# A change to a kernel

A Trainium2 kernel in Tile. Each change is traced through the code before it is run; then its result is given, and at the end why.

## The inputs

From the reference program:

~~~python
D_MODEL = 1024
BATCH = 1
SEQ = 512
DEPTH = 1
CHUNK = 64
M_HEADS = 4
M_HEAD_DIM = 256
M_WIDTH = M_HEADS * M_HEAD_DIM
SB_HEADS = 8
SB_HEAD_DIM = 128
SB_WIDTH = SB_HEADS * SB_HEAD_DIM
CONV_WIDTH = 4
Q_BLOCK = 128
N_BRANCH = 2
EPS = 1e-6
SPLIT_SIZES = (M_WIDTH, M_WIDTH, M_WIDTH,
               M_HEADS, M_HEADS,
               M_WIDTH, M_WIDTH,
               SB_WIDTH, SB_WIDTH, SB_WIDTH,
               SB_WIDTH,
               N_BRANCH * D_MODEL)
IN_COLS = 5 * M_WIDTH + 2 * M_HEADS + 4 * SB_WIDTH + N_BRANCH * D_MODEL
kernel_name = "hybrid_mlstm_stickbreaking_gated_merge"
_drawn_inputs = setup_inputs
def setup_inputs(seed: int = 0) -> dict:
    key = jax.random.key(seed)
    ks = jax.random.split(key, 13)
    f32 = jnp.float32
    x = jax.random.normal(ks[0], (BATCH, SEQ, D_MODEL), f32)
    norm_w = 1.0 + 0.02 * jax.random.normal(ks[1], (D_MODEL,), f32)
    w_in = jax.random.normal(ks[2], (D_MODEL, IN_COLS), f32) * D_MODEL ** -0.5
    b_in = 0.02 * jax.random.normal(ks[3], (IN_COLS,), f32)
    f_start = 3 * M_WIDTH + M_HEADS
    b_in = b_in.at[f_start:f_start + M_HEADS].add(jnp.linspace(3.0, 6.0, M_HEADS, dtype=f32))
    conv_w = jax.random.normal(ks[4], (CONV_WIDTH, 2 * M_WIDTH), f32) * CONV_WIDTH ** -0.5
    conv_b = 0.02 * jax.random.normal(ks[5], (2 * M_WIDTH,), f32)
    mlstm_norm_w = 1.0 + 0.02 * jax.random.normal(ks[6], (M_WIDTH,), f32)
    sb_q_norm_w = 1.0 + 0.02 * jax.random.normal(ks[7], (SB_HEAD_DIM,), f32)
    sb_k_norm_w = 1.0 + 0.02 * jax.random.normal(ks[8], (SB_HEAD_DIM,), f32)
    w_proj_m = jax.random.normal(ks[9], (M_WIDTH, D_MODEL), f32) * M_WIDTH ** -0.5
    w_proj_s = jax.random.normal(ks[10], (SB_WIDTH, D_MODEL), f32) * SB_WIDTH ** -0.5
    w_out = jax.random.normal(ks[11], (D_MODEL, D_MODEL), f32) * D_MODEL ** -0.5
    return {"x": x, "norm_w": norm_w, "w_in": w_in, "b_in": b_in,
            "conv_w": conv_w, "conv_b": conv_b, "mlstm_norm_w": mlstm_norm_w,
            "sb_q_norm_w": sb_q_norm_w, "sb_k_norm_w": sb_k_norm_w,
            "w_proj_m": w_proj_m, "w_proj_s": w_proj_s, "w_out": w_out}
def setup_inputs(seed=0):
    import zlib
    import numpy as np
    out = dict(_drawn_inputs(seed))
    spreads = {}
    factors = {'norm_w': 5.746,
     'conv_b': 8.0,
     'mlstm_norm_w': 8.0,
     'sb_q_norm_w': 8.0,
     'sb_k_norm_w': 8.0}
    for name, (base, spread) in spreads.items():
        noise = np.random.default_rng([zlib.crc32(name.encode()), seed]).standard_normal(out[name].shape)
        drawn = base * np.exp(spread * noise) if base else spread * noise
        out[name] = __import__('jax').numpy.asarray(drawn.astype(out[name].dtype))
    for name, factor in factors.items():
        out[name] = (out[name] * factor).astype(out[name].dtype)
    return out
~~~

## The kernel

This version passes the check below. Parts that the changes do not touch are left out, as marked.

~~~python
from contextlib import ExitStack
import concourse.bass as bass
import concourse.tile as tile
from concourse import mybir
from concourse._compat import with_exitstack
from concourse.masks import make_identity
F32 = mybir.dt.float32
FR = mybir.dt.float32r
BF = mybir.dt.bfloat16
AF = mybir.ActivationFunctionType
OP = mybir.AluOpType
D = 1024
T = 512
KT = 8
TB = 4
NQK = 18
# ... lines 17 to 31 stand in the diff
    ctx: ExitStack,
    tc: tile.TileContext,
    x: bass.AP,
    norm_w: bass.AP,
    w_in: bass.AP,
# ... lines 37 to 42 left out
    w_proj_m: bass.AP,
# ... lines 44 to 46 left out
):
    nc = tc.nc
    xf = x.flatten_outer_dims()
    of = out.flatten_outer_dims()
    def pool(name, bufs=1, **k):
# ... lines 52 to 54 left out
    sp = pool("sp")
    mp = pool("mp")
# ... lines 57 to 64 left out
    def blk(tag, dt=F32, shape=(512,), name=None, p=128):
        where = mp if tag in MISC else sp
        return where.tile([p] + list(shape), dt, name=name or tag, tag=tag, bufs=BUFS[tag])
    def two(tag, dt=F32, name=None):
        t = blk(tag, dt, (2, 512), name=name)
        return t[:, 0, :], t[:, 1, :]
    def dense_ps():
        return psd.tile([128, 512], F32, name="dps", tag="dps")
    def att_ps():
        return psa.tile([128, 512], F32, name="aps", tag="aps")
    def mm3(ps, ah, al, bh, bl, first, last):
        nc.tensor.matmul(ps, ah, bh, start=first, stop=False)
        nc.tensor.matmul(ps, ah, bl, start=False, stop=False)
        nc.tensor.matmul(ps, al, bh, start=False, stop=last)
    def split(src, hi, lo):
        nc.scalar.activation(hi, src, AF.Copy)
        nc.vector.tensor_tensor(lo, src, hi.bitcast(F32), op=OP.subtract)
    class Unit:
        def __init__(self, src, c0, rows=None):
            if rows is None:
                self.ap = src[:, c0:c0 + 128].rearrange("(k p) c -> p k c", p=128)
                self.shape = [KT, 128]
            else:
                self.ap = src[rows:rows + 256, c0:c0 + 512].rearrange("(k p) c -> p k c", p=128)
                self.shape = [2, 512]
            self.slow = None
# ... lines 91 to 95 left out
        def split(self):
            self.wh = blk("wh", FR, self.shape)
            self.wl = blk("wl", FR, self.shape)
            if self.by_dma:
                nc.scalar.activation(self.wh, self.st, AF.Copy)
                nc.scalar.activation(self.wl, self.st, AF.Copy, scale=-1.0)
                nc.gpsimd.dma_start(out=self.wl, in_=self.st, accum_op=OP.add)
            else:
                split(self.st, self.wh, self.wl)
    units = []
    def chan_group(src, c0, n, mov, evac, slow=None):
        for ct in range(n // 128):
            u = Unit(src, c0 + 128 * ct)
            def mm(half, u=u, ct=ct):
                if half == 0:
                    u.ps = dense_ps()
                for k in range(4 * half, 4 * half + 4):
                    mh, ml = mov(k)
                    mm3(u.ps, u.wh[:, k, :], u.wl[:, k, :], mh, ml, k == 0, k == KT - 1)
            u.mm = mm
            u.evac = lambda u=u, ct=ct: evac(ct, u.ps)
            u.slow = slow
            units.append(u)
    def tok_group(src, c0, sta, evac, first=False, b0=None, row=None):
        ps = [None] * TB
        n0 = len(units)
        def evacs(ps):
            rest = None
            for tb in range(TB):
                then = evac(tb, ps[tb])
# ... lines 126 to 130 left out
        if row is not None:
            later.setdefault(n0 + (0 if first else 2), []).append(lambda: row.append(bias_row(b0)))
        if first:
            for tb in range(TB):
                u = Unit(src, c0, 256 * tb)
                u.evac = lambda tb=tb: evac(tb, f_ps[tb])
                units.append(u)
            return
        for g in range(4):
            u = Unit(src, c0, 256 * g)
            def mm(half, u=u, g=g):
                for tb in (2 * half, 2 * half + 1):
                    if g == 0:
                        ps[tb] = dense_ps()
                    for i in range(2):
                        k = 2 * g + i
                        sh, sl = sta(k, tb)
                        mm3(ps[tb], sh, sl, u.wh[:, i, :], u.wl[:, i, :], k == 0, k == KT - 1)
            u.mm = mm
            u.heavy = g == 3
            u.evac = (lambda: evacs(ps)) if g == 3 else (lambda: None)
            units.append(u)
    def h_mov(k):
        return hh[:, k, :], hl[:, k, :]
# ... lines 155 to 161 stand in the diff
    x_t = []
    def load_x(tb):
        xt = sp.tile([128, D], F32, name="x", tag="A", bufs=4)
        n = D // 2 if tb == 0 else D
        for c in range(0, D, n):
            nc.sync.dma_start(xt[:, c:c + n], xf[tb * 128:(tb + 1) * 128, c:c + n])
        x_t.append(xt)
# ... lines 169 to 171 left out
    def rows(dst, lo, src, n):
        nc.sync.dma_start(dst[lo:lo + n, :], src.rearrange("(r p) -> r p", p=128))
    rows(v_rows, 0, norm_w, 8)
# ... lines 175 to 241 left out
    def x_tp(tb, g):
        tp = x_ps[tb, g] = att_ps()
        for j in range(4):
            kt = g * 4 + j
# ... lines 246 to 280 left out
    done = set()
    class SbSet:
        def __init__(self, s):
# ... lines 284 to 286 left out
            self.v = [None] * TB
            self.tz = {}
            self.count = {"q": 0, "k": 0, "v": 0}
        def z_group(self, dst=None):
            def evac(ct, ps):
                sg = blk("tmp")
                b = bias(32 + 4 * self.s + ct)
                nc.scalar.activation(sg, ps, AF.Sigmoid, bias=b)
                t = sg if dst is not None else blk("y", name="ys")
                nc.vector.scalar_tensor_tensor(t, ps, b, sg, op0=OP.add, op1=OP.mult)
                if dst is None:
                    y_s[4 * self.s + ct] = t
                else:
                    nc.sync.dma_start(dst[128 * ct:128 * ct + 128, :], t)
            chan_group(w_in, C_SZ + 512 * self.s, 512, h_mov, evac)
        def qk_group(self, name, c0):
            row = []
            half = []
            def evac(tb, ps):
                if tb % 2 == 0:
# ... lines 307 to 318 stand in the diff
            rr = tiny.tile([128, 8], F32, name="r" + name, bufs=8 if name == "q" else 4)
            r = rr[:, 0:4]
            junk = blk("om", BF, (128,), name="sqj")
            for h in range(4):
# ... lines 323 to 326 left out
            last = self.count[name] == TB
            if name == "q":
                rn = rr[:, 4:8]
                nc.gpsimd.tensor_scalar(rn, r, -1.0, None, op0=OP.mult)
# ... lines 331 to 333 left out
            else:
                def scale():
                    for h in range(4):
                        hs = slice(h * 128, (h + 1) * 128)
                        nc.vector.tensor_scalar(t[:, hs], t[:, hs], r[:, h:h + 1], None, op0=OP.mult)
# ... lines 339 to 354 stand in the diff
            for tb in range(TB):
                nc.vector.transpose(ty.rearrange("p b h n j -> p h b n j")[:, :, :, tb, :],
                                    self.raw[name][tb][:, 256 * g:256 * g + 256].rearrange("p (h b j) -> p h b j", h=2, j=32))
            def move():
                park = dp.tile([128, 1024], F32, name="t_d", tag="t_d", bufs=4)
                nc.sync.dma_start(park, ty.rearrange("p b h n j -> p (b h n j)"))
                def back():
                    tz = blk("qk", F32, (4, 256), name="tz")
                    self.tz[name, g] = tz
                    for b in range(4):
                        nc.sync.dma_start(tz[32 * b:32 * b + 32],
# ... lines 366 to 375 stand in the diff
            vl = blk("vl", FR)
            nc.scalar.activation(vh, t, AF.Copy)
            nc.vector.tensor_tensor(vl, t, vh.bitcast(F32), op=OP.subtract)
            self.v[tb] = (vh, vl)
            self.count["v"] += 1
            if self.count["v"] == TB:
                done.add(("v", self.s))
        def head(self, h):
            hs = slice(h * 128, (h + 1) * 128)
            tr = []
            for name in ("q", "k"):
                th, tl = own = two("qk", FR, name=name + "tt")
                tp = self.tz[name, h // 2].rearrange("p a (h i j) -> p h i a j", h=2, j=32)[:, h % 2]
                th, tl = [x.rearrange("p (i a j) -> p i a j", a=4, j=32) for x in own]
                split(tp, th, tl)
                tr.append(own)
            yield
            (qh, ql), (kh, kl) = tr
            a_all = sp.tile([128, 1280], F32, name="a_all", tag="A", bufs=4)
# ... lines 395 to 413 left out
            def chain(i):
                n = (i + 1) * 128
                om, be = oms[i], a_t[i]
                back = om[:, 0:n][:, ::-1]
# ... lines 418 to 448 left out
            park = dp.tile([4, 32, 4, 320], F32, name="a_d", tag="a_d", bufs=3)
# ... lines 450 to 459 left out
            def turn(js):
                n0, n1 = slot[js[0], js[0]], slot[TB - 1, js[-1]] + 1
                at = (n1 - n0) * 128
                ah, al = blk("y", FR, name="ath"), blk("y", FR, name="atl")
                split(az[:, :, n0:n1, :].rearrange("p b i j -> p i b j"),
                      *[x[:, 0:at].rearrange("p (i b j) -> p i b j", b=4, j=32) for x in (ah, al)])
                for j in js:
                    o, n = (slot[j, j] - n0) * 128, T - j * 128
                    a_parts[j] = ah[:, o:o + n], al[:, o:o + n]
# ... lines 469 to 483 left out
    NH = 4
    i_d, f_d, c_d, m_d, b_d, rb_d = [dp.tile([NH, T], F32, name=n)
# ... lines 486 to 495 left out
    def gates_prep():
        wg = wg_t[0]
        for c in range(2):
            src = gst[:, :, 4 * c:4 * c + 4]
# ... lines 500 to 502 left out
    def gates():
        def row(name, p=4):
            return blk("tmp", name=name, p=p)
        wg = wg_t[0]
        ps = att_ps()
# ... lines 508 to 517 left out
        defer(1, store)
    def by_token(dst, src):
        for j in range(TB):
            nc.sync.dma_start(dst[:, 4 * j:4 * j + 4], src[:, j * 128:(j + 1) * 128].rearrange("h p -> p h"))
    def gates_scan():
        def col(name):
            return tiny.tile([128, 16], F32, name=name, bufs=1)
        f, u, w, p = col("gf"), col("gu"), col("gw"), col("gp")
        by_token(f, f_d)
        yield
        yield
        nc.scalar.activation(u, f, AF.Abs)
        nc.scalar.activation(u, u, AF.Exp, scale=-1.0)
        nc.scalar.activation(w, u, AF.Sigmoid)
        yield
        nc.vector.tensor_scalar(w, u, 2.0, None, op0=OP.add)
        nc.vector.reciprocal(w, w)
        nc.vector.tensor_tensor(u, u, w, op=OP.mult)
# ... lines 536 to 541 stand in the diff
        nc.vector.scalar_tensor_tensor(f, f, 0.0, u, op0=OP.min, op1=OP.subtract)
# ... lines 543 to 566 stand in the diff
        yield
        bs = cst.tile([128, TB, NH], F32, name="bs")
        for j in range(TB):
            nc.sync.dma_start(bs[:, j, :], bass.AP(tensor=b_d.tensor, offset=b_d.offset + 128 * j + 127,
                                                   ap=[[0, 128], [T, NH]]))
        yield
        by_token(em.rearrange("p j h -> p (j h)"), m_d)
        yield
        for k in range(1, TB):
            n = TB - k
# ... lines 577 to 579 left out
    class MPair:
        def __init__(self, p):
            self.p = p
            self.prev = lambda: None
            self.tr = {"q": [], "k": []}
            self.v = []
        def o_group(self):
            def evac(ct, ps):
# ... lines 588 to 590 left out
            chan_group(w_in, C_MO + 512 * self.p, 512, h_mov, evac)
        def z_group(self, dst=None):
            def evac(ct, ps):
                sg = blk("tmp")
                b = bias(24 + 4 * self.p + ct)
                y = y_m[4 * self.p + ct]
                nc.scalar.activation(sg, ps, AF.Sigmoid, bias=b)
                nc.vector.scalar_tensor_tensor(sg, ps, b, sg, op0=OP.add, op1=OP.mult)
                nc.vector.scalar_tensor_tensor(y, sg, mnw(4 * self.p + ct), y, op0=OP.mult, op1=OP.mult)
            chan_group(w_in, C_MZ + 512 * self.p, 512, h_mov, evac)
        def qk_group(self, name, c0, o):
            def evac(ct, ps):
# ... lines 603 to 605 left out
                self.prev()
                acc = blk("acc")
                nc.vector.tensor_scalar(acc, t, cw(3, ch), cb(ch), op0=OP.mult, op1=OP.add)
                for j in (1, 2, 3):
# ... lines 610 to 616 stand in the diff
                    def high():
                        th, tl = two("qk", FR, name="m%st" % name)
                        nc.scalar.activation(th, t, AF.Copy)
# ... lines 620 to 627 stand in the diff
                if ct == 3 and name == "k":
                    def flush():
                        for _ in range(3):
                            self.prev()
                        self.prev = lambda: None
                    defer(1, flush)
            chan_group(w_in, c0 + 512 * self.p, 512, h_mov, evac, lambda: self.prev())
        def v_parts(self, tb, t):
            t = t.rearrange("p (h e) -> p h e", h=2)
            vh = blk("vh", FR, (576,))
            vl = blk("vl", FR, (2, 256))
            nc.gpsimd.memset(vh[:, 256:258].bitcast(F32), 1.0)
            dh = vh[:, 0:516].rearrange("p (h e) -> p h e", h=2)[:, :, 0:256]
            nc.scalar.activation(dh, t, AF.Copy)
            self.v.append((vh, vl))
            if not self.p:
                nc.scalar.activation(vl, t, AF.Copy, scale=-1.0)
                nc.gpsimd.dma_start(out=vl.rearrange("p h e -> p (h e)"), in_=t.rearrange("p h e -> p (h e)"), accum_op=OP.add)
                return lambda: None
            return lambda: nc.vector.tensor_tensor(vl, t, dh.bitcast(F32), op=OP.subtract)
        def v_group(self):
            row = []
            def evac(tb, ps):
                t = blk("tmp")
                nc.vector.tensor_tensor(t, ps, row[0], op=OP.add)
                return self.v_parts(tb, t)
# ... lines 654 to 661 stand in the diff
            w_all = blk("P5", shape=(1280,), name="w_all")
            for j in range(TB):
                lo = j * 128
                w = w_all[:, P_OFF[j]:P_OFF[j] + T - lo]
                nc.gpsimd.affine_select(out=w[:, 0:128], in_=rbc[:, lo:lo + 128], compare_op=OP.is_ge,
                                        fill=-1e30, base=0, channel_multiplier=-1, pattern=[[1, 128]])
            yield
            if hd == 0:
                nc.scalar.activation(em, em, AF.Exp, scale=-1.0)
            for j in range(TB):
                lo = j * 128
                w = w_all[:, P_OFF[j]:P_OFF[j] + T - lo]
                for i in range(j, TB):
                    s = slice((i - j) * 128, (i - j + 1) * 128)
# ... lines 676 to 681 stand in the diff
                sc = att_ps()
                at = 0
                for j in js:
                    lo = j * 128
                    for d in range(2):
                        mm3(sc[:, at:at + T - lo], kt[d][0][:, lo:lo + 128], kt[d][1][:, lo:lo + 128],
                            qt[d][0][:, lo:], qt[d][1][:, lo:], d == 0, d == 1)
                    at += T - lo
                o = P_OFF[js[0]]
                w = w_all[:, o:o + at]
                nc.vector.tensor_tensor(w, sc[:, 0:at], w, op=OP.mult)
                ph, pl = [t[:, o:o + at] for t in p_all]
                split(w, ph, pl)
                for j in js:
                    pp[j] = [t[:, P_OFF[j]:P_OFF[j] + T - 128 * j] for t in p_all]
            score((0,))
            yield
# ... lines 699 to 704 stand in the diff
                den = nm[:, 0:1] if h else nm[:, 256:257]
                sum_v = nm[:, 2:258] if h else nm[:, 0:256]
                for j in range(i + 1):
                    ph, pl = [x[:, (i - j) * 128:(i - j + 1) * 128] for x in pp[j]]
# ... lines 709 to 713 left out
                st = tiny.tile([128, 4], F32, name="hst", bufs=3)
                dn, ssq, r = st[:, 0:1], st[:, 1:2], st[:, 2:3]
                nc.vector.tensor_scalar(dn, den, -1.0, em[:, i, hd:hd + 1], op0=OP.mult, op1=OP.max)
                nc.vector.tensor_tensor(dn, dn, den, op=OP.max)
                nc.vector.reciprocal(dn, dn)
                nc.scalar.activation(hn, sum_v, AF.Square, scale=dn, accum_out=ssq)
                rstd(r, ssq, 256, EPS)
                nc.gpsimd.tensor_tensor(r, r, dn, op=OP.mult)
                return lambda: nc.scalar.activation(hn, sum_v, AF.Copy, scale=r)
            ht = sp.tile([128, 4, 2, TB, 32], F32, name="ht", tag="A", bufs=4)
            def turn(i):
                nc.vector.transpose(ht.rearrange("p a d n j -> p d a n j")[:, :, :, i, :],
                                    hns[:, i, :].rearrange("p (d a j) -> p d a j", d=2, j=32))
            scale = [num(0), num(1)]
            for i in (2, 3):
                yield
                for fn in scale:
                    fn()
                if i == 3:
                    turn(0)
                    turn(1)
                scale = [num(i)]
            yield
            scale[0]()
# ... lines 738 to 748 stand in the diff
            yield
            for d in range(2):
                y = y_m[2 * hd + d].rearrange("p (i b j) -> p i b j", i=TB, b=4)
                z = hz.rearrange("p b (d i j) -> p d i b j", d=2, j=32)[:, d]
                nc.vector.tensor_tensor(y, z, y, op=OP.mult)
    sets = [SbSet(0), SbSet(1)]
    pairs = [MPair(0), MPair(1)]
    sets[0].qk_group("q", C_SQ)
    form = {}
    def form_tiles(f):
        form[f] = [[blk("y", FR, (2, 256), name="form") for _ in range(2)] for _ in range(2)]
        return form[f]
    def form_sum(f, i):
        a11, a12, a21, a22 = h32[0, i], h32[0, 2 + i], h32[1, i], h32[1, 2 + i]
        out, a, b, op = {5: (a22, a22, a21, OP.subtract), 7: (a21, a11, a21, OP.subtract),
                         6: (a11, a22, a11, OP.add), 3: (a12, a11, a12, OP.subtract)}[f]
        nc.vector.tensor_tensor(out, a, b, op=op)
    def form_split(f, i):
        if i == 0:
            form_tiles(f)
        src = {5: h32[1, 2 + i], 7: h32[1, i], 6: h32[0, i], 3: h32[0, 2 + i]}[f]
        hi, lo = form[f][0][i], form[f][1][i]
        sign = -1.0 if f == 6 else 1.0
        nc.scalar.activation(hi, src, AF.Copy, scale=sign)
        nc.vector.scalar_tensor_tensor(lo, src, sign, hi.bitcast(F32), op0=OP.mult, op1=OP.subtract)
# ... lines 774 to 783 left out
    class Half:
# ... lines 785 to 798 left out
        def mm(self, tb):
            pr, first = self.pair, self.g == 0 and self.p in (1, 2, 5)
            key = {1: "a", 2: "c", 6: "a", 5: "b", 7: "a", 3: "b", 4: "a"}[self.p]
            if first:
                pr.bank[key, tb] = dense_ps() if key == "a" else att_ps()
            for i in range(2):
                k = 2 * self.g + i
                sh, sl = pr.sta[self.p](k, tb)
                begin, end = first and i == 0, self.g == 1 and i == 1
                again = self.p in (6, 7, 3, 4)
                for n, (a, w) in enumerate(((sh, self.wh), (sh, self.wl), (sl, self.wh))):
                    nc.tensor.matmul(pr.bank[key, tb], a, w[:, i, :], start=begin and n == 0,
                                     stop=end and n == 2, skip_group_check=again)
        def evac(self):
            if self.g:
                self.pair.evac(self.p)
    class Pair:
# ... lines 816 to 839 left out
        def load(self, name, g):
# ... lines 841 to 843 left out
            row, col = {"X": (0, 1), "Z": (1, 1), "Y": (0, 2), "V": (1, 2)}[name]
# ... lines 845 to 852 left out
        def rows(self):
            self.row = {}
            for n in (1, 2):
                self.row[n] = blk(("brow", "acc")[n - 1], name="prow")
                nc.sync.dma_start(self.row[n], bass.AP(tensor=b_in.tensor, offset=b_in.offset + self.c[n],
                                                       ap=[[0, 128], [1, 512]]))
        def copy(self, key, q):
            for tb in range(2):
                u = blk("om" if q == 12 else "tmp", shape=(516 if q == 12 else 512,), name="u")[:, 0:512]
                nc.scalar.activation(u, self.bank[key, tb], AF.Copy, scale=1.0 if q == 11 else -1.0)
                self.dst[q, tb] = u
        def add(self, key, q):
            if q != 21:
                u = [self.dst[q, tb] for tb in range(2)]
            d = blk("qk", F32, (2, 512), name="dst")
            for tb in range(2):
                t = d[:, tb, :]
                nc.vector.tensor_tensor(t, self.row[q % 10], self.bank[key, tb],
                                        op=OP.add if q % 10 == 1 else OP.subtract)
                if q != 21:
                    nc.gpsimd.dma_start(out=t, in_=u[tb], accum_op=OP.add)
                self.got[q % 10](2 * (q // 10 - 1) + tb, t)
        def evac(self, p):
            key = {1: "a", 2: "c", 6: "a", 5: "b", 7: "a", 3: "b", 4: "a"}[p]
# ... lines 877 to 885 stand in the diff
    def from_dram(n, tb, fn):
        t = blk("om", shape=(516,), name="vback")[:, 0:512] if n else blk("brow", name="vback")
        nc.sync.dma_start(t, v_park[n][128 * tb:128 * tb + 128, :])
        later.setdefault(now[0] + 1, []).insert(0, lambda: fn(tb, t))
    def park(dst, o, n=0):
        def evac(ct, ps):
# ... lines 892 to 904 stand in the diff
    for n, c in enumerate((2, 2, 2, 2, 3, 3)):
        at_unit(c, form_sum, (5, 7, 6)[n // 2], n % 2)
    for f, c in ((5, (4, 4)), (6, (5, 5)), (7, (6, 6)), (3, (7, 7))):
        for i in range(2):
            at_unit(c[i], form_split, f, i)
    for i in range(2):
        at_unit(3, form_sum, 3, i)
    def y_back(ct):
        y_s[ct] = blk("y", name="ys")
        nc.sync.dma_start(y_s[ct], z_park[128 * ct:128 * ct + 128, :])
# ... lines 915 to 927 stand in the diff
    pairs[0].o_group()
    pairs[0].z_group()
    pairs[0].qk_group("q", C_MQ, 0)
    pairs[0].qk_group("k", C_MK, 8)
# ... lines 932 to 940 stand in the diff
            for i, tag in enumerate(tags):
                dst[n + i] = blk(tag, shape=(516 if tag == "om" else 512,), name="gback")[:, 0:512]
                nc.sync.dma_start(dst[n + i], src[128 * (n + i):128 * (n + i) + 128, :])
        else:
            t = blk("qk", F32, (2, 512), name="gback")
# ... lines 946 to 953 stand in the diff
    def split_y(src, dst, k):
        th, tl = dst[k]
        split(src[k], th, tl)
    def y_early(k):
        def run():
            ysp[k] = two("qk", FR, name="ys") if k < 4 else (blk("vh", FR, (576,), name="ysh")[:, 0:512],
                                                              blk("vl", FR, name="ysl"))
            split_y(y_s, ysp, k)
        return run
    def y_big():
        big["h"] = hp.tile([128, 8, T], FR, name="yh", tag="hh")
        big["l"] = hp.tile([128, 8, T], FR, name="yl", tag="hl")
    def y_late(src, dst, k, at):
        def run():
            if not big:
                y_big()
            dst[k] = big["h"][:, at, :], big["l"][:, at, :]
            split_y(src, dst, k)
        return run
    def y_own(k):
        def run():
            ymp[k] = blk("y", FR, name="ymh"), blk("y", FR, name="yml")
            split_y(y_m, ymp, k)
        return run
    def ps_evac(ct, ps):
        nc.vector.tensor_tensor(gs_t[ct], ps, gs_t[ct], op=OP.mult)
    chan_group(w_proj_s, 0, D, lambda k: ysp[k], ps_evac)
    merged = []
    mgl = []
    def pm_evac(ct, ps):
        g, t = gs_t[ct], gm_t[ct]
        nc.vector.tensor_tensor(t, ps, t, op=OP.mult)
        nc.vector.tensor_tensor(t, t, g, op=OP.add)
        th = blk("y", FR, name="mgh")
        if ct % 2 == 0:
            mgl.extend(two("qk", FR, name="mgl"))
        tl = mgl[ct]
        nc.scalar.activation(th, t, AF.Copy)
        merged.append((th, tl))
        if ct >= 4:
            a = gm_t[ct - 4]
            nc.vector.tensor_tensor(g[:, 0:256], a[:, 256:512], t[:, 256:512], op=OP.add)
            nc.vector.tensor_tensor(g[:, 256:512], g[:, 0:256], a[:, 0:256], op=OP.subtract)
        nc.vector.tensor_tensor(tl, t, th.bitcast(F32), op=OP.subtract)
        if ct >= 4:
            nc.vector.tensor_tensor(a[:, 0:256], a[:, 0:256], a[:, 256:512], op=OP.subtract)
# ... lines 1000 to 1006 stand in the diff
    def s_turn(which, j):
        if not s_t:
            s_t[12] = hp.tile([128, 8, T], FR, name="s12", tag="hh")
            s_t[34] = hp.tile([128, 8, T], FR, name="s34", tag="hl")
        split(gs_t[4 + j] if which == 12 else gm_t[j], s_t[which][:, j, :], s_t[which][:, 4 + j, :])
    def w_load(name, g, tag):
        r, c = {"B11": (0, 0), "B12": (0, 512), "B21": (512, 0), "B22": (512, 512)}[name]
        where = mp if tag == "stg" else sp
        t = where.tile([128, 2, 512], F32, name=name, tag=tag, bufs=BUFS[tag])
# ... lines 1016 to 1020 left out
    def t3(g):
        d = raw["T3", g] = raw["B12", g]
        nc.vector.tensor_tensor(d, raw["B22", g], d, op=OP.subtract)
# ... lines 1024 to 1046 left out
        for n, (g, tb) in enumerate([(0, 0), (0, 1), (1, 0), (1, 1), (1, 2), (1, 3), (0, 2), (0, 3)]):
# ... lines 1048 to 1054 left out
    class Product:
        def __init__(self, p, sta, name, g, ps, tag=None, evac=None):
# ... lines 1057 to 1072 left out
        def mm(self, tb):
            n = 256 if (self.p, tb) == (3, 1) else 512
            if self.g == 0:
                bank[self.p, tb] = [self.ps()[:, 0:n] for _ in range(512 // n)]
            for c, ps in enumerate(bank[self.p, tb]):
                self.part(tb, ps, slice(c * n, (c + 1) * n))
# ... lines 1079 to 1083 left out
    def add(g, tb, src, store=False):
        t = xr[g, tb]
        parts = src if isinstance(src, list) else [src]
        n = 512 // len(parts)
        for c in range(0, 512, n):
            nc.vector.tensor_tensor(t[:, c:c + n], parts[c // n], t[:, c:c + n], op=OP.add)
            if store:
                (nc.scalar if c else nc.sync).dma_start(
                    of[tb * 128:(tb + 1) * 128, g * 512 + c:g * 512 + c + n], t[:, c:c + n])
# ... lines 1093 to 1097 left out
        for tb in range(2):
# ... lines 1099 to 1102 left out
        for tb in range(2):
            add(0, tb, bank[2, tb], True)
    def p6():
        for tb in range(2):
# ... lines 1107 to 1109 left out
        for tb in range(2):
            add(1, 2 + tb, bank[5, tb])
        for tb in range(2):
            add(1, tb, bank[5, tb])
    def p7():
        for tb in range(2):
            nc.vector.tensor_tensor(u[tb], u[tb], bank[7, tb][0], op=OP.add)
        for tb in range(2):
            add(0, 2 + tb, u[tb])
        for tb in range(2):
            add(1, 2 + tb, u[tb], True)
    def p4():
        for tb in range(2):
            add(0, 2 + tb, bank[4, tb], True)
    def p3():
        for tb in range(2):
            add(1, tb, bank[3, tb], True)
    for p, sta, name, ps, tag, evac in (
            (1, a_sta(0, 0), "B11", dense_ps, None, p1),
            (2, a_sta(4, 0), "B21", dense_ps, "stg", p2),
            (6, s_sta(2), "T2", att_ps, None, p6),
            (5, s_sta(1), "T1", att_ps, None, p5),
            (7, s_sta(3), "T3", dense_ps, None, p7),
# ... lines 1133 to 1195 left out
    def first_mm(tb):
        def mm(half):
            if half == 0:
                f_ps.append(dense_ps())
            n = 4 if tb else 5
            for k in range(n) if half == 0 else range(n, KT):
                sh, sl = h_sta(k, tb)
                wh, wl = f_w[k]
                nc.tensor.matmul(f_ps[tb], sh, wh, start=k == 0, stop=False)
                nc.tensor.matmul(f_ps[tb], sl, wh, start=False, stop=False)
                nc.tensor.matmul(f_ps[tb], sh, wl, start=False, stop=k == KT - 1)
        return mm
    for tb in range(TB):
        units[tb].mm = first_mm(tb)
    later.setdefault(3, []).append(turn_vecs)
    later.setdefault(GATES_PREP, []).extend([gates_fill, gates_prep])
    act = []
    pend = [(GATES_SCAN, 1, lambda: True, gates_scan)]
    later.setdefault(GATES_START, []).append(gates)
    for s in (0, 1):
        for h in range(4):
            pend.append((SB_START[4 * s + h], 1,
                         lambda s=s: ("k", s) in done, lambda s=s, h=h: sets[s].head(h)))
# ... lines 1219 to 1232 stand in the diff
        later.setdefault(n_gates + (3 + k // 2 if k < 6 else 8), []).append(
            y_late(y_m, ymp, k, k) if k < 5 else y_own(k))
    N = len(units)
    count = {"loaded": 4, "ready": 4}
    def fetch(n):
        while count["loaded"] < min(N, n):
            units[count["loaded"]].load()
            count["loaded"] += 1
    def ahead(c):
        while count["ready"] < min(N, c + AHEAD + 1):
            fetch(count["ready"] + 1)
            units[count["ready"]].split()
            count["ready"] += 1
        fetch(c + LOADS + 1)
    for c in range(N):
        now[0] = c
        if 0 < c < TB:
            ahead(c)
        if c and units[c - 1].slow:
            units[c - 1].slow()
            ahead(c)
        due = later.pop(c, [])
        if c > n_proj - 9:
            ahead(c)
        if c:
            units[c - 1].evac()
        for fn in due:
# ... lines 1260 to 1265 stand in the diff
            x_hh(1, 0)
            x_hl(1, 0, 1, 2, 3)
            x_norm(2)
            x_mul(2)
# ... lines 1270 to 1276 left out
        for g in list(act):
            if c in REST:
# ... lines 1279 to 1290 left out
    now[0] = N
# ... lines 1292 to 1296 left out
def kernel(**inputs):
# ... lines 1298 to 1304 left out
    for name in _INS:
        a = _np.ascontiguousarray(inputs[name])
        arrays[f"in_{name}_dram"] = a
        args.append(nc.dram_tensor(f"in_{name}_dram", a.shape, _mybir.dt.from_np(a.dtype), kind="ExternalInput").ap())
    for i, (shape, dtype) in enumerate(_OUTS):
        dt = _mybir.dt.from_np(_np.dtype(dtype))
        args.append(nc.dram_tensor(f"out_{i}_dram", shape, dt, kind="ExternalOutput").ap())
# ... lines 1312 to 1315 left out
~~~

## The check

Each version is built for the chip and then run in the instruction-level simulator with its race detector on. The run must end, and the outputs must be finite and agree with the reference within bounds. A version can fail by a data race, a semaphore race, a deadlock, NaN or inf, wrong values, a read of memory that it has not written, or a refusal by the build. The simulator fills memory that was never written with NaN and refuses most reads of bytes that still belong to an earlier tile. Tile gives a tile its slot at its first write; tiles of one tag take their slots in the order in which the code first writes them, while other ready work may be reordered; a deadlock over slots is found when the kernel is built.

## Change 1, to the kernel above

~~~diff
--- before.py
+++ after.py
@@ -17,15 +17,20 @@
 EPS = 1e-6
 C_MQ, C_MK, C_MV, C_MI, C_MF, C_MO, C_MZ = 0, 1024, 2048, 3072, 3076, 3080, 4104
 C_SQ, C_SK, C_SV, C_SZ, C_GM, C_GS = 5128, 6152, 7176, 8200, 9224, 10248
-PAIRS = 2
+PAIRS = 3
 FILL = 4
 E = 4 + FILL + 14 * PAIRS
-SB_START = [E + n for n in (-1, 2, 5, 8, 14, 16, 18, 20)]
-M_START = [E + n for n in (37, 41, 54, 60)]
-GATES_PREP, GATES_START, GATES_SCAN = E - 3, E - 1, E + 26
-TURN = {"q": (9, 13), "k": (30, 32)}
-TZ_BACK = {("q", 0): E - 10, ("q", 1): E + 2, ("k", 0): E - 3, ("k", 1): E + 3}
-REST = {E + n for n in (7, 48)}
+SB_START = [E + n for n in (-1, 2, 5, 8, 11, 14, 16, 18)]
+M_START = [E + n for n in (32, 36, 48, 50)]
+GATES_PREP, GATES_START, GATES_SCAN = E - 3, E - 1, E + 4
+TURN = {("q", 0): (9, 13), ("k", 0): (30, 32), ("q", 1): (E + 7, E + 8), ("k", 1): (E + 5, E + 6)}
+TZ_BACK = {("q", 0): (E - 10, E + 2), ("k", 0): (E - 9, E + 3), ("q", 1): (E + 9, E + 13), ("k", 1): (E + 9, E + 14)}
+NORM = {("k", 0): (24, 25, 20, 21), ("q", 1): (41, 45, E + 2, E + 3), ("k", 1): (E + 0, E + 1, E - 3, E - 2)}
+SCALE = {0: (27, 28, 22, 23), 1: (E + 2, E + 3, E - 1, E + 0)}
+PARTS = (14, 17, 29, 31)
+YE = (-3, -3, -2, -2, -1)
+M_SCORE = [E + n for n in (34, 38, 50, 54)]
+REST = {E + n for n in (7,)}
 AHEAD, LOADS = 2, 4
 @with_exitstack
 def tile_hybrid_layer(
@@ -155,7 +160,7 @@
     def h_sta(k, tb):
         ts = slice(tb * 128, (tb + 1) * 128)
         return hh[:, k, ts], hl[:, k, ts]
-    later = {}
+    later, after = {}, {}
     now = [0]
     def defer(n, fn):
         later.setdefault(now[0] + n, []).append(fn)
@@ -307,12 +312,8 @@
                     half.extend(two("qk", name=name + "raw"))
                 t = half[tb]
                 nc.vector.tensor_tensor(t, ps, row[0], op=OP.add)
-                if name == "q" and self.s == 0:
-                    later.setdefault((5, 5, 6, 7)[tb], []).append(lambda: self.norm(name, tb, t))
-                else:
-                    n = {"q": (0, 1, 2, 3), "k": (0, 0, 1, 1)}[name][tb]
-                    (defer if n else lambda n, fn: fn())(n, lambda: self.norm(name, tb, t))
-            tok_group(w_in, c0 + 512 * self.s, h_sta, evac, name == "q" and self.s == 0, c0 + 512 * self.s, row)
+                later.setdefault((5, 5, 6, 7)[tb], []).append(lambda: self.norm(name, tb, t))
+            tok_group(w_in, c0, h_sta, evac, True, c0, row)
         def norm(self, name, tb, t):
             self.raw[name][tb] = t
             ssq = tiny.tile([128, 4], F32, name="ssq", bufs=2)
@@ -339,16 +340,10 @@
                     if last:
                         done.add(("k", self.s))
                         self.turns(name)
-                if self.s:
-                    defer(1, scale)
-                else:
-                    later.setdefault((27, 28, 22, 23)[tb], []).append(scale)
+                later.setdefault(SCALE[self.s][tb], []).append(scale)
         def turns(self, name):
             for g in range(2):
-                if self.s:
-                    defer({"q": (1, 2), "k": (1, 2)}[name][g], lambda g=g: self.turn(name, g))
-                else:
-                    later.setdefault(TURN[name][g], []).append(lambda g=g: self.turn(name, g))
+                later.setdefault(TURN[name, self.s][g], []).append(lambda g=g: self.turn(name, g))
         def turn(self, name, g):
             ty = sp.tile([128, 4, 2, TB, 32], F32, name="ty", tag=("qk", "A")[self.s],
                          bufs=BUFS[("qk", "A")[self.s]])
@@ -366,10 +361,7 @@
                                           park.rearrange("(a i) (b x) -> i b a x", a=4, b=4)[:, b])
                     if name == "q":
                         defer(max(2, E - 2 - now[0]), lambda: nc.vector.tensor_scalar(tz, tz, qkw, None, op0=OP.mult))
-                if self.s:
-                    defer(1, back)
-                else:
-                    later.setdefault(TZ_BACK[name, g], []).append(back)
+                later.setdefault(TZ_BACK[name, self.s][g], []).append(back)
             defer(1, move)
         def v_parts(self, tb, t):
             vh = blk("vh", FR, (576,))[:, 0:512]
@@ -536,6 +528,8 @@
         nc.vector.tensor_tensor(w, u, u, op=OP.mult)
         nc.vector.tensor_scalar(p, w, 2.0 / 17, 2.0 / 15, op0=OP.mult, op1=OP.add)
         for c in (13, 11, 9, 7, 5, 3, 1):
+            if c in (13, 9, 5):
+                yield
             nc.vector.tensor_tensor(p, p, w, op=OP.mult)
             nc.vector.tensor_scalar(p, p, 2.0 / c, None, op0=OP.add)
         nc.vector.tensor_tensor(u, u, p, op=OP.mult)
@@ -543,24 +537,19 @@
         nc.sync.dma_start(l_d, f)
         yield
         yield
-        def rows(name):
-            t = sp.tile([NH, 2, T], F32, name=name, tag="A", bufs=4)
-            return t[:, 0, :], t[:, 1, :]
-        f, gi = rows("gfi")
+        f, gi, m, rb = [blk("y", p=NH, name="g" + name) for name in ("f", "i", "m", "rb")]
         for j in range(TB):
             nc.sync.dma_start(f[:, j * 128:(j + 1) * 128], l_d[:, 4 * j:4 * j + 4].rearrange("p h -> h p"))
         nc.sync.dma_start(gi, i_d)
-        m, msk = rows("gmk")
-        nc.gpsimd.memset(msk, 1.0)
-        nc.gpsimd.memset(msk.rearrange("p (b t) -> p b t", b=TB)[:, :, 0:1], 0.0)
         yield
         yield
-        b, c = rows("gbc")
         nc.vector.tensor_tensor_scan(m, f, gi, 0.0, op0=OP.add, op1=OP.max)
-        nc.vector.tensor_tensor_scan(b, msk, f, 0.0, op0=OP.mult, op1=OP.add)
-        nc.vector.tensor_tensor(msk, b, m, op=OP.subtract)
-        nc.vector.tensor_tensor(c, gi, b, op=OP.subtract)
-        for d, src in ((c_d, c), (m_d, m), (b_d, b), (rb_d, msk)):
+        for j in range(TB):
+            b = f[:, j * 128:(j + 1) * 128]
+            nc.vector.tensor_tensor_scan(b, b, b, 0.0, op0=OP.add, op1=OP.bypass)
+        nc.vector.tensor_tensor(rb, f, m, op=OP.subtract)
+        nc.vector.tensor_tensor(gi, gi, f, op=OP.subtract)
+        for d, src in ((c_d, gi), (m_d, m), (b_d, f), (rb_d, rb)):
             nc.sync.dma_start(d, src)
         yield
         by_token(c_lag[0].rearrange("p j h -> p (j h)"), c_d)
@@ -610,7 +599,7 @@
                     nc.vector.scalar_tensor_tensor(acc[:, j:], t[:, 0:T - j], cw(3 - j, ch), acc[:, j:],
                                                    op0=OP.mult, op1=OP.add)
                 self.prev()
-                nc.scalar.activation(t, acc, AF.Sigmoid)
+                after.setdefault(now[0], []).append(lambda: nc.scalar.activation(t, acc, AF.Sigmoid))
                 def mult():
                     nc.vector.scalar_tensor_tensor(t, acc, 1.0 if name == "q" else 0.0625, t,
                                                    op0=OP.mult, op1=OP.mult)
@@ -620,8 +609,8 @@
                         self.tr[name].append((th, tl))
                         def low():
                             nc.vector.tensor_tensor(tl, t, th.bitcast(F32), op=OP.subtract)
-                            if ct == 3:
-                                done.add(("m" + name, self.p))
+                            if ct % 2:
+                                done.add(("m" + name, 2 * self.p + ct // 2))
                         self.prev = low
                     self.prev = high
                 self.prev = mult
@@ -654,8 +643,6 @@
             tok_group(w_in, C_MV + 512 * self.p, h_sta, evac, False, C_MV + 512 * self.p, row)
         def head(self, h):
             hd = 2 * self.p + h
-            qt = self.tr["q"][2 * h:2 * h + 2]
-            kt = self.tr["k"][2 * h:2 * h + 2]
             rbc = blk("om", shape=(516,))
             nc.sync.dma_start(rbc[:, 0:T], bass.AP(tensor=rb_d.tensor, offset=rb_d.offset + T * hd,
                                                    ap=[[0, 128], [1, T]]))
@@ -676,6 +663,10 @@
                     src = w[:, s] if i == j else rbc[:, i * 128:(i + 1) * 128]
                     nc.scalar.activation(w[:, s], src, AF.Exp, bias=c_lag[i - j][:, j, hd:hd + 1])
             yield
+            while now[0] < M_SCORE[hd] or not ("mk", hd) in done:
+                yield
+            qt = self.tr["q"][2 * h:2 * h + 2]
+            kt = self.tr["k"][2 * h:2 * h + 2]
             p_all = [sp.tile([128, 1280], FR, name="p_all", tag="A", bufs=4) for _ in range(2)]
             pp = {}
             def score(js):
@@ -699,6 +690,8 @@
             score((1,))
             score((2, 3))
             yield
+            if hd == 2:
+                yield
             hns = blk("P5", shape=(TB, 256), name="hns")
             def num(i):
                 nm = att_ps()
@@ -738,11 +731,13 @@
             turn(2)
             yield
             turn(3)
-            yield
+            if not self.p:
+                yield
             hz = sp.tile([128, 4, 256], F32, name="hz", tag="A", bufs=4)
             park = dp.tile([128, 1024], F32, name="h_d", tag="h_d", bufs=2)
             nc.sync.dma_start(park, ht.rearrange("p a d n j -> p (a d n j)"))
-            yield
+            if not self.p:
+                yield
             for a in range(4):
                 nc.sync.dma_start(hz[32 * a:32 * a + 32],
                                   park.rearrange("(b i) (a x) -> i a b x", a=4, b=4)[:, a])
@@ -877,9 +872,9 @@
             q = {1: 11, 2: 11, 6: 12, 5: 22, 7: 22, 3: 12, 4: 21}[p]
             (self.copy if p in (1, 6, 5) else self.add)(key, q)
     def to_norm(s, name):
-        return lambda tb, t: later.setdefault((24, 25, 20, 21)[tb], []).append(lambda: sets[s].norm(name, tb, t))
+        return lambda tb, t: after.setdefault(NORM[name, s][tb], []).append(lambda: sets[s].norm(name, tb, t))
     def to_parts(s):
-        return lambda tb, t: later.setdefault((14, 17, 29, 31)[tb], []).append(lambda: sets[s].v_parts(tb, t))
+        return lambda tb, t: later.setdefault(PARTS[tb], []).append(lambda: sets[s].v_parts(tb, t))
     v_park = [dp.tile([T, 512], F32, name="v_park") for _ in range(2)]
     def to_dram(n):
         return lambda tb, t: defer(4, lambda: nc.sync.dma_start(v_park[n][128 * tb:128 * tb + 128, :], t))
@@ -892,13 +887,14 @@
             ct += n
             t = blk("tmp", name="gpark")
             nc.scalar.activation(t, ps, AF.Sigmoid, bias=bias(o + ct))
-            nc.sync.dma_start(dst[128 * ct:128 * ct + 128, :], t)
+            nc.scalar.dma_start(dst[128 * ct:128 * ct + 128, :], t)
         return evac
     gs_park, gm_park = [dp.tile([D, T], F32, name=n) for n in ("gs_park", "gm_park")]
     z_park = dp.tile([512, T], F32, name="z_park")
     sets[0].z_group(z_park)
     Pair(C_SV, C_SK, to_parts(0), to_norm(0, "k"))
     Pair(C_SV + 512, C_MV, to_dram(0), to_dram(1))
+    Pair(C_SQ + 512, C_SK + 512, to_norm(1, "q"), to_norm(1, "k"))
     assert len(units) == E
     def at_unit(c, fn, *a):
         later.setdefault(c, []).append(lambda: fn(*a))
@@ -915,13 +911,12 @@
     for ct in range(4):
         at_unit(E + 4 + 2 * ct, y_back, ct)
     for tb in range(TB):
-        at_unit(E + 19 + tb, from_dram, 0, tb, sets[1].v_parts)
-        at_unit(E + 30 + tb, from_dram, 1, tb, lambda tb, t: pairs[0].v_parts(tb, t)())
-    sets[1].qk_group("q", C_SQ)
-    sets[1].qk_group("k", C_SK)
-    sets[1].z_group()
+        at_unit(E + (14, 17, 18, 19)[tb], from_dram, 0, tb, sets[1].v_parts)
+        at_unit(E + 31 + tb, from_dram, 1, tb, lambda tb, t: pairs[0].v_parts(tb, t)())
     chan_group(w_in, C_GS, 512, h_mov, park(gs_park, 48))
     chan_group(w_in, C_GM, 512, h_mov, park(gm_park, 40))
+    sets[1].z_group()
+    chan_group(w_in, C_GS + 512, 512, h_mov, park(gs_park, 48, 4))
     def weave(n, *order):
         b = len(units) - n
         units[b:] = [units[b + i] for i in order]
@@ -932,9 +927,11 @@
     weave(16, 0, 1, 2, 3, 8, 4, 9, 5, 10, 6, 11, 7, 12, 13, 14, 15)
     pairs[1].o_group()
     pairs[1].z_group()
-    pairs[1].v_group()
     pairs[1].qk_group("q", C_MQ, 0)
     pairs[1].qk_group("k", C_MK, 8)
+    weave(12, 4, 0, 5, 1, 8, 9, 2, 6, 7, 3, 10, 11)
+    pairs[1].v_group()
+    chan_group(w_in, C_GM + 512, 512, h_mov, park(gm_park, 40, 4))
     gs_t, gm_t = [None] * 8, [None] * 8
     def gate_back(src, dst, n, tags=None):
         if tags:
@@ -946,8 +943,6 @@
             nc.sync.dma_start(t, src[128 * n:128 * n + 256, :].rearrange("(i p) t -> p i t", p=128))
             for i in range(2):
                 dst[n + i] = t[:, i, :]
-    chan_group(w_in, C_GS + 512, 512, h_mov, park(gs_park, 48, 4))
-    chan_group(w_in, C_GM + 512, 512, h_mov, park(gm_park, 40, 4))
     n_gates = len(units)
     big = {}
     ysp, ymp = [None] * 8, [None] * 8
@@ -1000,7 +995,7 @@
             nc.vector.tensor_tensor(a[:, 256:512], t[:, 0:256], g[:, 256:512], op=OP.subtract)
     chan_group(w_proj_m, 0, D, lambda k: ymp[k], pm_evac)
     n_proj = len(units)
-    for un in units[n_proj - 3:] + [units[E + n] for n in (11, 13)]:
+    for un in units[n_proj - 3:] + [units[E + n] for n in (11, 13, 20, 22, 24, 40, 42, 44, 46)]:
         un.by_dma = True
     s_t = {}
     raw = {}
@@ -1219,14 +1214,14 @@
     for p in (0, 1):
         for h in range(2):
             pend.append((M_START[2 * p + h], 1,
-                         lambda p=p: ("mk", p) in done, lambda p=p, h=h: pairs[p].head(h)))
+                         lambda: True, lambda p=p, h=h: pairs[p].head(h)))
     at_unit(n_gates - 1, gate_back, gs_park, gs_t, 0, ("brow", "om", "om", "acc"))
     for n in (0, 2):
         at_unit(n_gates + 2, gate_back, gs_park, gs_t, 4 + n)
         at_unit(n_gates + 4, gate_back, gm_park, gm_t, n)
         at_unit(n_gates + 8, gate_back, gm_park, gm_t, 4 + n)
     for k in range(5):
-        later.setdefault(n_gates - 1, []).append(y_early(k))
+        after.setdefault(n_gates + YE[k], []).append(y_early(k))
     for k in range(5, 8):
         later.setdefault(n_gates, []).append(y_late(y_s, ysp, k, k))
     for k in range(8):
@@ -1260,6 +1255,8 @@
             fn()
         ahead(c)
         units[c].mm(0)
+        for fn in after.pop(c, []):
+            fn()
         if c == 0:
             x_tp(1, 0)
             x_tp(1, 1)
~~~

### Trace

1. Hunks in diff order.
- Constants: `PAIRS = 3`, so E = 4 + 4 + 42 = 50 (was 36). New tables NORM, SCALE, PARTS, YE, M_SCORE; TURN and TZ_BACK are keyed by set.
- `later, after = {}, {}`.
- `qk_group`, `norm`, `turns`, `turn`: set 1 moves from deferrals to table units (tags "qk", "A").
- `gates_scan`: three extra yields, four "y" tiles replace three "A" tiles, the masked scan becomes four block scans.
- mLSTM `evac`: Sigmoid goes to `after`; `done` key becomes ("mk", head).
- `head`: waits for M_SCORE; yields change for heads 2 and 3.
- `to_norm` and `to_parts` use the tables; the gate park DMA moves to `nc.scalar`.
- Third `Pair`; group order and weave change; more `by_dma` units.
- `y_early` goes to `after`; the unit loop drains `after`.

2. Unit count. The first group gives 4 units, `z_group(z_park)` gives 4 (FILL), and pairs give 14 each at 8, 22 and 36, ending at 50. `assert len(units) == E` holds.

3. Are the third pair's results ready at the NORM units? A Pair runs products 1, 2, 5, 6, 7, 3, 4, two units each, evacuated when g is 1. For units 36 to 49: product 2 evacuates at c = 40 and delivers q blocks 0, 1 (NORM 41, 45). Product 7 at 46 delivers k blocks 2, 3 (47, 48). Product 3 at 48 delivers k blocks 0, 1 (50, 51). Product 4 at 50 delivers q blocks 2, 3 (52, 53). Every registration precedes its pop. For pair one, product 7 at 18 meets 20, 21 and product 3 at 20 meets 24, 25.

4. Is `after` drained too late for `later`? `after.pop(c, [])` follows `units[c].mm(0)`. `norm` for k appends its `scale` at SCALE: set 1 norms at 50, 51, 47, 48 give scales at 52, 53, 49, 50. `last` is true for the fourth norm, block 1 at 51, whose scale at 53 is also the latest. Set 0 norms at 24, 25, 20, 21 give 27, 28, 22, 23. No key is already popped.

5. Turns of set 1. k: registered at 53, turned at 55 and 56, moved at 56 and 57, back at 59 and 64. q: last norm at 53, turned at 57 and 58, moved at 58 and 59, back at 59 and 63, scaled by `defer(max(2, E - 2 - now[0]), ...)` at 61 and 65. Head 4 starts at E + 11 = 61 and head 6 at 66. The due list runs before `units[c].mm(0)` and before the generators in `for g in list(act)`, so the scale at 61 is emitted before head 4's `split(tp, th, tl)`.
For set 0, q is back at 40 and 52 and scaled at 48 and 54, k is back at 41 and 53, and heads 0 and 2 start at 49 and 55. This closes.

6. Values for set 1's v. `from_dram` at 64, 67, 68, 69 runs `v_parts` one unit later: 65, 68, 69, 70, which is head 4's start plus 4, 7, 8, 9. Before, it was plus 6, 7, 8, 9. No block comes later relative to the head.

7. Gate scan. `nc.vector.tensor_tensor_scan(b, b, b, 0.0, op0=OP.add, op1=OP.bypass)`: the two passing scans show the form (state op0 in0) op1 in1, since `m` is max(f + state, gi) and the old `b` was msk * state + f. With bypass keeping the first operand, the result is the running sum of each 128 columns from 0. The mask restarted at the same columns, so the sums agree. In place, each element is consumed at its own step. `m` is scanned from the raw f earlier in the code. `rb` is f - m and `gi` becomes gi - f, matching msk and c; the stores map c_d, m_d, b_d, rb_d accordingly. All four tiles are written before they are read, by DMA or by the scan or the subtract.

8. Gate timing. The start is at 54; with the added yields and the pause at E + 7 = 57, the stores fall near 65 and the loads of `em`, `bs` and `c_lag` within several units after. M head 0 starts at 82, reading rb_d and later `c_lag`. No early read arises.

9. Deferred Sigmoid. `t` is first needed by `mult`, which runs from `slow` at the next qk unit's evacuation or from the flush one unit later. The Sigmoid is drained in the same unit as its own evac, so it precedes `mult` always.

10. Weave of pair 1. The twelve units are z 0-3, q 4-7, k 8-11; the order gives q0 z0 q1 z1 k0 k1 z2 q2 q3 z3 k2 k3 at E + 36 to E + 47. `self.prev` is shared by q and k: each qk evac runs the earlier unit's mult by `slow`, then high and low, whatever the name. Lists fill q0 q1, k0 k1, q2 q3, k2 k3, each in channel order. k1 is unit 91, and its low runs at q2's evac, c = 94, adding ("mk", 2). k3 is unit 97, evac 98, flush 99, adding ("mk", 3).

11. M heads. Scores are at 84, 88, 100, 104. Pair 0's k1 is unit 79 and its low comes at 81; k3's flush comes at 83. All are before M_SCORE, and the slices of `self.tr` are now taken after the wait.
Pair 0's v parts are emitted at 82 to 85, and head 0's first `num` is at 86. Pair 1's v group is units 98 to 101 and evacuates at 102; head 2 scores at 100 and 101, resumes at 102, and the added `if hd == 2` yield puts `num(0)` at 103. Whether `then` (the vl subtract) is emitted by 103 depends on lines 126 to 130, which are left out; an immediate call or a deferral of one unit is in time.

12. Slots of "A" (4). Heads 2 and 3 claim p2a, p2b, ht2, p3a, p3b, ht3, hz2, hz3. p3b waits for p2a, released by head 2's last `num`, which needs neither p3b nor later "A" tiles. hz2 can take ht2's slot, since the `park` DMA that reads ht2 is emitted before hz2's first write. "P5": the order w2, w3, hns2, hns3 lets hns2 follow w2, whose last use is head 2's score. No cycle appears. The set 1 `ty` tiles on "A" are released by their own `move`, one unit later.

13. Slots of "y", "qk", "om". The forms take 16 "y" tiles, whose product use ends with pair three's product 3 at 47; afterwards y_s holds 8, y_m 8, the gates 4 for a few units, and each turn 2. BUFS is left out, so the total cannot be formed, but every temporary is released by work that does not wait on a later "y" tile. For "qk" near 53, four tz, four raw and two heads' pairs are 12 at most; the old order held the same kinds together. The "om" tiles of `vback` and `rbc` interleave from 81 to 84 and are each consumed within about a unit.

14. Removed yields for pair 1. `hz` is filled from `park` directly after the store. The dependency is on a DRAM tile that Tile tracks, so a completion wait stands between the two; the Trainium skill says the queue alone would not order them. The yield before the final multiply stays.

15. Tail. n_gates = 106. Second-half gate parks evacuate at 63 to 66 and 103 to 106; the gm read-backs of the second half are at 114 and 116. `nc.scalar.dma_start` is a plain SBUF to DRAM copy, which the Trainium skill lists as hardware-generated from ScalarE. `y_early` at 103 to 105 reads y_s finished by 62, before the projection at 106. The `by_dma` indices all name chan units, and the accumulate stays on `nc.gpsimd`, as the skill requires.

16. Weighing. No read comes before its writer, and no table key is missed. The riskiest new access is head 2's `num` reading pair 1's `vl`, held off by `if hd == 2: yield`; behind it stand slot counts in BUFS that cannot be totalled. The forecast is a pass, with a slot deadlock the main residual.

Verdict before the run: it passes the check (chance of passing: 77 in 100).

### Result

The version passed the check. It also gave the right result on a Trainium2 chip.

## Why change 1 passed

A near version deadlocked:

~~~text
DeadlockException: Deadlock detected!
Tile gback_5178 (needed by I-5179, InstDMACopy from kernel.py::936) is waiting for a slot of tag 'brow' of pool 'mp' (bufs=1); all of that tag's slots are held by brow_5134.
If the tiles on a line above must be live at the same time, raise bufs= for their tag or give some of them another tag.
  line 1322, in kernel: with _tile.TileContext(nc) as tc:
~~~

From that version to this one (the hunks that bear on the fault; 12 others are left out):

~~~diff
--- before.py
+++ after.py
@@ -915,5 +918,4 @@
     sets[1].z_group()
     chan_group(w_in, C_GS + 512, 512, h_mov, park(gs_park, 48, 4))
-    chan_group(w_in, C_GM + 512, 512, h_mov, park(gm_park, 40, 4))
     def weave(n, *order):
         b = len(units) - n
@@ -928,5 +930,7 @@
     pairs[1].qk_group("q", C_MQ, 0)
     pairs[1].qk_group("k", C_MK, 8)
+    weave(12, 4, 0, 5, 1, 8, 9, 2, 6, 7, 3, 10, 11)
     pairs[1].v_group()
+    chan_group(w_in, C_GM + 512, 512, h_mov, park(gm_park, 40, 4))
     gs_t, gm_t = [None] * 8, [None] * 8
     def gate_back(src, dst, n, tags=None):
~~~

The tightest place is the slot of tag `brow`, which has `bufs=1` by the message. `at_unit(n_gates - 1, gate_back, ...)` gives its first tile to `brow`. `pairs[1].v_group()` has its bias row read by `nc.vector.tensor_tensor(t, ps, row[0], op=OP.add)`; `bias_row` is left out, but the held tile's name, `brow_5134`, fits it.

In this version the v group is units 98 to 101 and all four blocks are evacuated at 102. The second `C_GM` group follows at 102 to 105, so n_gates is 106 and the read-back at 105 comes after the row's last read.

In the near version that `C_GM` group stood earlier, at 66 to 69, and the v group was last, at 102 to 105. Its row, loaded at 104, is read only at 106, one unit after `gback` asks for the slot at 105. That fits the message: `gback_5178` waits for `brow`, held by `brow_5134`. Why the later reads could not proceed first is not printed; likely they wait on work behind the read-back.

The rule, from the task text and the message: a tile gets its slot at its first write, and a one-slot tag must be freed by reads that can finish without the newcomer. In the old kernel the v group preceded the qk groups, far ahead of `n_gates - 1`.

The trace in hindsight. The outcome was right, but no step examined `brow`; steps 11 and 15 held its numbers (v evacuation at 102, n_gates 106) without comparing them with the read-back at 105. Step 16 left slots as a general doubt.

Step 15 is false: "the gm read-backs of the second half are at 114 and 116". Both calls use `n_gates + 8`, so both are at 114, still after the parks at 103 to 106.

Step 12 lists the "A" tiles in the order of their `tile` calls, not of their first writes. By the yields, `p3a` and `p3b` are first written at 104 by head 3's `score`, and `ht2` only at 105 by `turn(0)`; `hz2` at 107 comes before `ht3` at 108. So among these tiles it is `ht2`, not `p3b`, that waits for `p2a`. Head 2's last `num` still frees that slot without needing `ht2`, so the finding of no cycle stands.

Step 15's "y_s finished by 62" is false: only the z factors are there by 62, and each stick-breaking `head` multiplies into y_s at its end, in left-out lines; the last starts at 68 and does so at 77, still before `y_early` at 103. Step 13's claim that every temporary is released was a guess; step 11 left `then` open. The pass settles these slot and timing doubts for this version.

To carry over. When unit groups are reordered, list for each one-slot tag the unit of the old tile's last read and the unit of the next tile's first write, and check that the read comes first.
